# A change to a kernel

A Trainium2 kernel in Tile for eight cores. Each change is traced through the code before it is run; then its result is given, and at the end why.

## The inputs

From the reference program:

~~~python
D_MODEL = 1024
BATCH = 1
SEQ = 512
DEPTH = 1
D_MIX = D_MODEL
D_SSM = D_MIX // 2
D_FNO = D_MIX - D_SSM
SSM_GROUP = 16
N_SSM_GROUPS = D_SSM // SSM_GROUP
SSM_STATE = 64
N_FOURIER_GROUPS = 4
FOURIER_GROUP = D_FNO // N_FOURIER_GROUPS
DT_MIN = 1e-3
DT_MAX = 1e-1
PEER_HEADS = 8
PEER_NKEYS = 128
PEER_EXPERTS = PEER_NKEYS * PEER_NKEYS
PEER_TOPK = 16
PEER_QDIM = 256
PEER_HALF = PEER_QDIM // 2
PEER_BLOCK = 128
RMS_EPS = 1e-6
kernel_name = "hybrid_s5_fnet_peer_encoder_block"
~~~

## The kernel

This version passes the check below. Parts that the changes do not touch are left out, as marked.

~~~python
import math
import ml_dtypes
import numpy as np
import concourse.bass as bass
from concourse import mybir
A = mybir.AluOpType
AF = mybir.ActivationFunctionType
BF = mybir.dt.bfloat16
F32 = mybir.dt.float32
U32 = mybir.dt.uint32
ET = mybir.EngineType
U16 = mybir.dt.uint16
PSUM = bass.MemoryType.PSUM
G8 = [list(range(8))]
ALL8 = ("core_a", "core_b", "hbm")
MAGIC = 12582912.0
NEG = -3.0e38
SEGS = [(0, 1, 16), (1, 1, 8), (2, 2, 5), (4, 4, 3), (8, 8, 1)]
NCAND = sum(n * m for _, n, m in SEGS)
def input_shard_spec():
    return {
        "x": (None, ALL8, None),
# ... lines 23 to 66 left out
def kernel(tc, ins, outs):
    nc = tc.nc
    V, P, S, T = nc.vector, nc.gpsimd, nc.scalar, nc.tensor
# ... lines 70 to 73 left out
    ck_d = nc.inline_tensor(ck_np, name="c_k")
    x = ins["x"][0]
    out = outs[0][0]
    SIZE = {BF: 2, F32: 4, U32: 4}
    def bc(ap, dim, shape):
        return ap.unsqueeze(dim).to_broadcast(shape)
    def pe_t(o, i, idn):
        T.transpose(o, i, idn)
    with (
# ... lines 83 to 85 left out
        tc.tile_pool(name="ps", bufs=2, space=PSUM) as pp,
        tc.tile_pool(name="dr", bufs=1, space=bass.MemoryType.DRAM) as dp,
        tc.manual_schedule(engines={ET.PE, ET.Activation, ET.DVE, ET.Pool}),
    ):
        def ps_tp():
            return pp.tile([128, 1024], BF, name="tp", tag="tp")
        def ps_mm():
            return pp.tile([128, 512], F32, name="mm", tag="mm")
        def ps_acc(dt=F32):
            return pp.tile([128, 512 if dt == F32 else 1024], dt, name="acc", tag="acc", bufs=4)
        def warm(n):
            w_ = ps_acc()
            for _ in range(n):
                T.matmul(w_[:, 0:512], lhsT=ident, rhs=cbf[:, 0:512], start=True, stop=True)
        class Region:
            def __init__(self, off, size):
                self.off, self.end = off, off + size
                self.cur = off
            def tile(self, name, shape, dt=F32):
                n = SIZE[dt]
                for d in shape[1:]:
                    n *= d
                n = (n + 31) // 32 * 32
                assert self.cur + n <= self.end, (name, self.cur + n - self.end)
                t_ = sp.tile(shape, dt, name=name, offset=self.cur)
                self.cur += n
                return t_
            def sub(self, size):
                r = Region(self.cur, size)
                self.cur += size
                assert self.cur <= self.end
                return r
            def again(self):
                return Region(self.off, self.end - self.off)
        class Exchange:
            def __init__(self, outs_, n=1):
                self.cm = tc.collective(replica_groups=G8, shared_outs=[o[:] for o in outs_], sems=n)
                self.cc, self.outs, self.n = self.cm.__enter__(), outs_, []
            def send(self, dst, src, **kw):
                self.n.append(self.cc.remote_dma_broadcast_einops(
                    dst, src, remote_sem=self.cc.sems[len(self.n)], **kw))
            def close(self):
                for sem, n, o in zip(self.cc.sems, self.n, self.outs):
                    self.cc.wait_inc(sem, n, acquire=[o[:]])
                self.cm.__exit__(None, None, None)
        mem = Region(0, 207 * 1024 + 864)
        K = 1024
        cbf = mem.tile("cbf", [128, 820], BF)
        cf = mem.tile("cf", [128, 256])
        ck = mem.tile("ck", [128, 328], BF)
        ident = cbf[:, 0:128]
        ut_off = mem.cur
        UT = mem.tile("UT", [128, 8, 2048], BF)
        h2T = mem.tile("h2T", [128, 8, 64], BF)
        x2 = mem.tile("x2", [128, 512])
        gfin = mem.tile("gfin", [64, 256], BF)
        mhalf = mem.tile("mhalf", [128, 4])
        kiota = mem.tile("kiota", [128, 128], U32)
        rH, rV, rU, rQ, rS, rW, rG, rT, rX = (
            mem.sub(8 * K), mem.sub(32 * K), mem.sub(32 * K), mem.sub(36 * K), mem.sub(5 * K),
            mem.sub(16 * K), mem.sub(8 * K), mem.sub(8 * K), mem.sub(8 * K))
        rM = mem
        x2d = dp.tile([64, 1024], F32, name="x2d")
        bm = rH.tile("bm", [128, 4, 2, 2, 128], BF)
        cm = rH.tile("cm", [128, 4, 2, 2, 128], BF)
        h1x = [rV.tile(f"h1x{i}", [128, 8, 64, 4], BF) for i in range(2)]
        win_s = rV.tile("win_s", [128, 8, 64], BF)
        win_f = rV.tile("win_f", [128, 8, 128], BF)
        winT = rV.tile("winT", [128, 1024], BF)
        W = rV.tile("W", [128, 8, 128], BF)
        rWt = rV.sub(4 * 2304)
        wtmp = [rWt.tile(f"w{i}", [128, 4, 9, 16]) for i in range(4)]
        wc = rV.tile("wc", [128, 4, 2, 8, 16], BF)
        rVa = rV.sub(4 * K + 640)
        rVc = rQ.again()
        U = [rU.tile(f"U{i}", [128, 4, 1024], BF) for i in range(4)]
        wq = rS.tile("wq", [128, 8, 256], BF)
        sk = rS.tile("sk", [128, 2, 128], BF)
        skT = rS.tile("skT", [128, 2, 128], BF)
        wout = rW.tile("wout", [128, 8, 1024], BF)
        wglu = rG.tile("wglu", [64, 8, 512], BF)
        tab = rT.tile("tab", [128, 4, 2, 257], BF)
        mixT = rT.tile("mixT", [128, 8, 64], BF)
        rXa = rX.again()
        rXh = rX.again()
        xo64 = rXh.tile("xo64", [64, 1024], BF)
        h1n = rXh.tile("h1n", [64, 1024], BF)
        h1T = rXh.tile("h1T", [128, 2, 64, 4], BF)
        Wp = rS.again().tile("Wp", [128, 8, 4, 48], BF)
        xown = rM.tile("xown", [128, 512], BF)
        rMr = rM.sub(3 * K + 512)
        rMt = rM.sub(2 * K)
        are = rM.tile("are", [128, 4], BF)
        aim = rM.tile("aim", [128, 4], BF)
        br = rM.tile("br", [128, 2, 4, 16], BF)
        cl = rM.tile("cl", [128, 2, 2, 64], BF)
        dv = rM.tile("dv", [128, 4], BF)
        grow = [rM.tile(f"grow{i}", [8, 128], BF) for i in range(2)]
        g12 = rM.tile("g12", [128, 16], BF)
        g1, g2 = g12[:, 0:8], g12[:, 8:16]
        gf4 = rM.tile("gf4", [4, 256], BF)
        wf_raw = rM.tile("wf_raw", [128, 64], BF)
        ztab = rM.tile("ztab", [128, 2])
        lsr8 = rM.tile("lsr8", [128, 8], BF)
        nc.sync.dma_start(out=xo64[:], in_=x)
        nc.scalar.dma_start(out=lsr8[:], in_=bc(ins["ssm_log_step"][0].rearrange("d g -> (d g)"), 0, [128, 8]))
        for eng, t_, nm in ((nc.sync, aim, "ssm_a_im"), (nc.gpsimd, are, "ssm_a_re")):
            eng.dma_start(
                out=t_[:].rearrange("p (d q) -> p d q", d=2),
                in_=ins[nm][0].rearrange("d (q g) p -> (g p) d q", g=2),
            )
        V.memset(ztab[:], 0.0)
        V.memset(dv[:], 0.0)
        S.activation(ztab[:, 1:2], ztab[:, 0:1], AF.Exp)
        nc.sync.dma_start(out=cbf[:], in_=cbf_d[:])
        nc.gpsimd.dma_start(out=grow[0][:], in_=ins["norm1_g"][0].rearrange("(a p) -> a p", p=128))
        nc.gpsimd.dma_start(out=ck[:], in_=ck_d[:])
        P.memset(mhalf[:], -0.5)
        epst = rM.tile("epst", [128, 1])
        P.memset(epst[:], 1e-6)
        pid = nc.sync.partition_id()
        w_in = ins["w_in"][0].rearrange("(a p) c -> p a c", p=128)
        gpair = nc.s_assert_within((pid >> 1) * 128 + 512, 512, 896,
                                   skip_runtime_bounds_check_because="pid < 8")
        nc.sync.dma_start(out=win_s[:], in_=w_in[:, :, bass.ds(pid * 64, 64)])
        ex0 = Exchange(h1x, 2)
        for ri, nm in ((0, "ssm_b_re"), (1, "ssm_b_im")):
            nc.sync.dma_start(
                out=br[:, ri].rearrange("p (d q) c -> p d q c", d=2),
                in_=ins[nm][0].rearrange("d (q g) p c -> (g p) d q c", g=2),
            )
        nc.sync.dma_start(out=win_f[:], in_=w_in[:, :, bass.ds(gpair, 128)])
        for ri, nm in ((0, "ssm_c_re"), (1, "ssm_c_im")):
            nc.sync.dma_start(out=cl[:, ri, 0, :], in_=ins[nm][0].rearrange("d g c p -> (d g c) p"))
        nc.sync.dma_start(out=wf_raw[:], in_=ins["w_fourier"][0, 0])
        ue = ins["expert_u"][0].rearrange("(b i p) d -> b i p d", p=128, i=4)
        def after(dma, inst):
            tc.add_manual_dep(dma.ins, inst.ins.name,
                              mybir.DependencyInfo(mybir.DependencyClass.Sync, mybir.DependencyReason.DATA),
                              reason="keeps the DMA queues free for an exchange")
        def load_u(b, inst=None, i0=0, i1=4):
            for i in range(i0, i1):
                d_ = nc.sync.dma_start(out=U[b][:, i, :], in_=ue[b, i])
                if inst is not None:
                    after(d_, inst)
        def ut(n):
            e, x = n // 2 * 2, n % 2
            tpu_ = ps_acc(BF)
            for a in range(4):
                for i in range(2):
                    pe_t(tpu_[:, (a * 2 + i) * 128:(a * 2 + i + 1) * 128],
                         U[e // 4][:, e % 4 + i, (x * 4 + a) * 128:(x * 4 + a + 1) * 128], ident)
            return lambda evac: evac(out=UT[:, 4 * x:4 * x + 4, e * 128:(e + 2) * 128], in_=tpu_[:].rearrange("p (a k) -> p a k", a=4))
        st = rM.tile("st", [128, 4, 2, 64], BF)
        V.memset(bm[:], 0.0)
        V.memset(Wp[:], 0.0)
        V.memset(st[:], 0.0)
        step = rM.tile("step", [128, 4])
        ar = rM.tile("ar", [128, 4])
        at = rM.tile("at", [128, 4])
        den = rM.tile("den", [128, 2, 4])
        tm = rM.tile("tm", [128, 4])
        ari = rM.tile("ari", [128, 2, 4])
        kix = ck[:].rearrange("p (a k) -> p a k", a=4)
        mag = rM.tile("mag", [128, 4, 20])
        junk = rMt.again().tile("junk", [64, 1024], BF)
        s1 = rM.tile("s1", [64, 2])
        r1 = rM.tile("r1", [64, 1])
        S.activation(junk[:, 0:512], xo64[:, 0:512], AF.Square, accum_out=s1[:, 0:1])
        V.scalar_tensor_tensor(out=junk[:, 512:1024], in0=xo64[:, 512:1024], scalar=1.0, in1=xo64[:, 512:1024],
                               op0=A.mult, op1=A.mult, accum_out=s1[:, 1:2])
        for g in range(2):
            S.activation(step[g * 64:g * 64 + 64, :].rearrange("p (d q) -> p d q", d=2),
                         lsr8[g * 64:g * 64 + 64].rearrange("p (d q g) -> p d q g", d=2, g=2)[:, :, :, g], AF.Exp)
        V.tensor_scalar(out=r1[:], in0=s1[:, 0:1], scalar1=s1[:, 1:2], scalar2=1.0 / 1024, op0=A.add, op1=A.mult)
        V.tensor_scalar(out=r1[:], in0=r1[:], scalar1=1e-6, scalar2=None, op0=A.add)
        V.tensor_tensor(out=ar[:], in0=are[:], in1=step[:], op=A.mult)
        V.tensor_tensor(out=mag[:], in0=bc(ar[:], 2, [128, 4, 20]), in1=kix[:, :, 0:20], op=A.mult)
        V.scalar_tensor_tensor(out=at[:], in0=aim[:], scalar=1.0 / (2 * math.pi), in1=step[:],
                               op0=A.mult, op1=A.mult)
        S.activation(mag[:], mag[:], AF.Exp)
        S.activation(ztab[:, 1:2], ztab[:, 0:1], AF.Sin)
        def trig(reg, lo_, n):
            an = reg.tile(f"an{n}", [128, 2, 4, n])
            rnd = reg.tile(f"rnd{n}", [128, 2, 4, n])
            return (
                lambda e: e.tensor_tensor(out=an[:, 0], in0=bc(at[:], 2, [128, 4, n]),
                                          in1=kix[:, :, lo_:lo_ + n], op=A.mult),
                lambda e: e.tensor_scalar(out=an[:, 1], in0=an[:, 0], scalar1=0.25, scalar2=None, op0=A.add),
                lambda e: e.tensor_scalar(out=rnd[:], in0=an[:], scalar1=MAGIC, scalar2=MAGIC, op0=A.add,
                                          op1=A.subtract),
                lambda e: e.tensor_tensor(out=an[:], in0=an[:], in1=rnd[:], op=A.subtract),
                lambda dst: S.activation(dst[:], an[:], AF.Sin, scale=6.2831845),
            )
        trs = rM.tile("trs", [128, 2, 4, 18])
        trr = rMr.tile("trr", [128, 2, 4, 64])
        ts_ = trig(rVa.again(), 0, 18)
        tr_ = trig(rVc, 18, 64)
        aord = (0, 1, 4, 5, 2, 3, 6, 7)
        tpg = ps_acc(BF)
        pe_t(tpg[:, 0:8], grow[0][:], ident[0:8, 0:8])
        P.tensor_tensor(out=r1[:], in0=r1[:], in1=mhalf[0:64, 0:1], op=A.pow)
        ts_[0](V)
        ts_[1](V)
        V.tensor_copy(out=g12[:, 0:8], in_=tpg[:, 0:8])
        ts_[2](V)
        V.tensor_scalar(out=h1n[:], in0=xo64[:], scalar1=r1[:], scalar2=None, op0=A.mult)
        ts_[3](V)
        ts_[4](trs)
        tpi = [ps_tp(), ps_tp()]
        for a in aord:
            o = (a // 4 * 2 + a % 2) * 64
            pe_t(tpi[a % 4 // 2][:, o:o + 64], h1n[:, a * 128:(a + 1) * 128], ident[0:64, 0:64])
        V.tensor_tensor(out=den[:, 0], in0=are[:], in1=are[:], op=A.mult)
        V.tensor_tensor(out=tm[:], in0=aim[:], in1=aim[:], op=A.mult)
        V.tensor_tensor(out=den[:, 0], in0=den[:, 0], in1=tm[:], op=A.add)
        for i in range(2):
            h1dep = V.tensor_tensor(
                out=h1T[:, i].rearrange("p t (h j) -> p h j t", h=2),
                in0=tpi[i][:, 0:256].rearrange("p (h j t) -> p h j t", h=2, j=2),
                in1=bc(g1.rearrange("p (h j) -> p h j", h=2)[:, :, 2 * i:2 * i + 2], 3, [128, 2, 2, 64]), op=A.mult)
        for i in range(2):
            ex0.send(h1x[i][:].rearrange("p r t a -> p r (t a)"), h1T[:, i].rearrange("p t a -> p (t a)"),
                     repeat="R p f -> S p R f")
        ex0.close()
        V.reciprocal(den[:, 0], den[:, 0])
        V.tensor_tensor(out=ari[:, 0], in0=are[:], in1=den[:, 0], op=A.mult)
        V.tensor_tensor(out=ari[:, 1], in0=aim[:], in1=den[:, 0], op=A.mult)
        S.copy(out=cl[:, :, 1, :], in_=cl[:, :, 0, :])
        p1, p2, ws, rbc = [rXa.tile(nm, [128, 4, 2, 64]) for nm in ("p1", "p2", "ws", "rbc")]
        P.tensor_copy(out=Wp[:, :, :, 16:32], in_=win_s[:].rearrange("p a (x c) -> p a x c", x=4))
        tr_[0](P)
        tr_[1](P)
        cw_ps = ps_acc()
        cw = rM.tile("cw", [128, 128], BF)
        tpw = [ps_acc(BF), ps_acc(BF)]
        for a in range(8):
            pe_t(tpw[a // 4][:, a % 4 * 128:(a % 4 + 1) * 128], win_f[:, a, :], ident)
        for i in range(2):
            S.copy(out=winT[:, i * 512:(i + 1) * 512], in_=tpw[i][:, 0:512])
        T.matmul(cw_ps[:, 0:64], lhsT=cbf[:, 128:256], rhs=wf_raw[:], start=True, stop=True)
        T.matmul(cw_ps[:, 64:128], lhsT=cbf[:, 256:384], rhs=wf_raw[:], start=True, stop=True)
        S.copy(out=cw[:], in_=cw_ps[:, 0:128])
        tpc = ps_acc(BF)
        for ri in range(2):
            pe_t(tpc[:, ri * 128:(ri + 1) * 128], cl[:, ri].rearrange("p a b -> p (a b)"), ident)
        w2ps = [ps_mm(), ps_mm()]
        for a in range(8):
            T.matmul(w2ps[a // 4][:, (a % 4) * 128:(a % 4 + 1) * 128], lhsT=winT[:, a * 128:(a + 1) * 128], rhs=cw[:],
                     start=True, stop=True)
        P.tensor_copy(out=rbc[:].rearrange("p a r n -> p a (r n)"), in_=bc(mag[:, :, 19], 2, [128, 4, 128]))
        P.memset(rbc[:, :, :, 0:1], 0.0)
        after(nc.sync.dma_start(out=grow[1][:], in_=ins["norm2_g"][0].rearrange("(a p) -> a p", p=128)), h1dep)
        for g in range(2):
            after(nc.sync.dma_start(out=dv[g * 64:g * 64 + 16], in_=ins["ssm_d"][0].rearrange("g c -> c g")), h1dep)
        for i in range(4):
            after(nc.sync.dma_start(out=tab[:, i], in_=tab_d[:, i]), h1dep)
        load_u(0, h1dep, 0, 2)
        after(nc.sync.dma_start(out=wglu[:], in_=ins["w_glu"][0].rearrange("(r p) c -> p r c", p=64)), h1dep)
        after(nc.sync.dma_start(out=gf4[:], in_=ins["final_g"].rearrange("(a n) -> a n", n=256)), h1dep)
        after(nc.sync.dma_start(out=cf[:], in_=cf_d[:]), h1dep)
        after(nc.sync.dma_start(out=xown[:], in_=x.rearrange("t (h n) -> h t n", h=2)), h1dep)
        for r2_ in range(4):
            after(nc.sync.dma_start(out=wout[:, r2_ * 2:r2_ * 2 + 2, :],
                              in_=ins["w_out"][0].rearrange("(a p) c -> p a c", p=128)[:, r2_ * 2:r2_ * 2 + 2, :]), h1dep)
        pw = rM.tile("pw", [128, 2, 4, 18])
        npw = rM.tile("npw", [128, 2, 4, 9])
        V.tensor_tensor(out=pw[:, 1], in0=mag[:, :, 0:18], in1=trs[:, 0], op=A.mult)
        V.tensor_tensor(out=pw[:, 0], in0=mag[:, :, 0:18], in1=trs[:, 1], op=A.mult)
        t1 = rM.tile("t1", [128, 4, 4])
        cc_ = rM.tile("cc_", [128, 3, 4])
        V.tensor_tensor(out=t1[:, 1], in0=pw[:, 1, :, 17], in1=ari[:, 1], op=A.mult)
        V.tensor_tensor(out=t1[:, 3], in0=pw[:, 1, :, 17], in1=ari[:, 0], op=A.mult)
        V.scalar_tensor_tensor(out=t1[:, 0], in0=pw[:, 0, :, 17], scalar=-1.0, in1=ari[:, 0], op0=A.add, op1=A.mult)
        V.scalar_tensor_tensor(out=t1[:, 2], in0=pw[:, 0, :, 17], scalar=-1.0, in1=ari[:, 1], op0=A.add, op1=A.mult)
        V.tensor_tensor(out=cc_[:, 0], in0=t1[:, 0], in1=t1[:, 1], op=A.add)
        V.tensor_tensor(out=cc_[:, 2], in0=t1[:, 3], in1=t1[:, 2], op=A.subtract)
        V.tensor_tensor(out=cc_[:, 1], in0=t1[:, 2], in1=t1[:, 3], op=A.subtract)
        bb = rM.tile("bb", [128, 2, 4, 16])
        tb = rM.tile("tb", [128, 2, 4, 16])
        V.tensor_tensor(out=bb[:], in0=br[:], in1=cc_[:, 0].unsqueeze(1).unsqueeze(3).to_broadcast([128, 2, 4, 16]),
                        op=A.mult)
        V.tensor_tensor(out=tb[:], in0=br[:, ::-1], in1=bc(cc_[:, 1:3], 3, [128, 2, 4, 16]), op=A.mult)
        S.activation(npw[:], pw[:, :, :, 0:9], AF.Copy, scale=-1.0)
        V.tensor_tensor(out=bb[:], in0=bb[:], in1=tb[:], op=A.add)
        rVb = rVa.again()
        csel = rVb.tile("csel", [128, 2, 4, 16])
# ... lines 373 to 378 left out
        def outer(eng, o, scal, mat, n):
            eng.tensor_tensor(
                out=o, in0=bc(scal, 3, [128, 4, n, 16]), in1=bc(mat, 2, [128, 4, n, 16]), op=A.mult
            )
        w1, w2, w3, w4 = [t_[:, :, 0:8, :] for t_ in wtmp]
        outer(P, w3, pw[:, 0, :, 9:17], bb[:, 1], 8)
        outer(P, w4, pw[:, 1, :, 9:17], bb[:, 0], 8)
        outer(V, w1, pw[:, 0, :, 9:17], bb[:, 0], 8)
        outer(V, w2, pw[:, 1, :, 9:17], bb[:, 1], 8)
        V.tensor_tensor(out=wc[:, :, 0], in0=w1, in1=w2, op=A.subtract)
        zc = rM.tile("zc", [128, 4, 128], BF)
        uT = rM.tile("uT", [128, 2, 2, 64], BF)
        ups = ps_acc()
        def umm(i, j0, j1):
            h = h1x[i][:].rearrange("p r (t tau lo) a -> p a tau lo r t", tau=4, lo=2)
            for j in range(j0, j1):
                for q in range(2):
                    for t2 in range(2):
                        for g in range(2):
                            for th_ in range(2):
                                o = g * 64 + th_ * 32
                                T.matmul(
                                    ups[o:o + 32, q * 128:(q + 1) * 128].rearrange("p (l r t) -> p l r t", l=2, r=8),
                                    lhsT=Wp[:, aord[4 * i + j], 2 * q + g, 16 - 16 * t2:48 - 16 * t2],
                                    rhs=h[:, j, 2 * th_ + t2],
                                    start=i == 0 and j == 0 and q == 0 and t2 == 0,
                                    stop=i == 1 and j == 3 and q == 1 and t2 == 1)
        def bmt(ri, cps):
            tpp = ps_tp()
            for i in range(8):
                dq, lo = i // 2, i % 2
                for g in range(2):
                    sl = slice(g * 64, (g + 1) * 64)
                    pe_t(tpp[sl, i * 64:(i + 1) * 64],
                         wc[sl, dq, ri, lo * 4:lo * 4 + 4, :].rearrange("p t c -> p (t c)"), ident[sl, sl])
            for g in range(2):
                sl = slice(g * 64, (g + 1) * 64)
                cps[g](out=bm[sl, :, ri, :, sl], in_=tpp[sl, 0:512].rearrange("p (a l k) -> p a l k", a=4, l=2))
        bbh = rM.tile("bbh", [128, 2, 4, 16], BF)
        for h in range(2):
            S.copy(out=W[:, 4 * h:4 * h + 4, :], in_=w2ps[h][:].rearrange("p (a c) -> p a c", a=4))
        S.copy(out=bbh[:], in_=bb[:])
        tt_ = rMt.again().tile("tt_", [128, 2, 2, 2, 128], BF)
        S.copy(out=tt_[:].rearrange("p q l g k -> p (q l g k)").bitcast(F32), in_=ztab[:, 0:1].to_broadcast([128, 512]))
        S.copy(out=cm[:].rearrange("p a r g k -> p (a r g k)").bitcast(F32), in_=ztab[:, 0:1].to_broadcast([128, 1024]))
        tr_[2](V)
        tr_[3](V)
        tr_[4](trr)
        V.tensor_tensor(out=wc[:, :, 1], in0=w3, in1=w4, op=A.add)
        umm(0, 0, 4)
        bmt(0, (S.copy, S.copy))
        umm(1, 0, 2)
        clm = rVb.tile("clm", [128, 4, 2, 9, 16], BF)
        rV2 = Region(rQ.off + 8 * K, 9 * K + 256)
        v1, v2, v3, v4 = [rV2.tile(f"v{i}", [128, 4, 9, 16]) for i in range(4)]
        outer(P, v3[:], npw[:, 1], csel[:, 0], 9)
        outer(P, v4[:], npw[:, 0], csel[:, 1], 9)
        outer(V, v1[:], pw[:, 0, :, 0:9], csel[:, 0], 9)
        bmt(1, (V.tensor_copy, V.tensor_copy))
        outer(V, v2[:], pw[:, 1, :, 0:9], csel[:, 1], 9)
        umm(1, 2, 4)
        S.copy(out=uT[:].rearrange("p q l c -> p (q l c)"), in_=ups[:, 0:256])
        dgd = rM.tile("dgd", [128, 2, 16], BF)
        for g in range(2):
            d64, d16 = slice(g * 64, g * 64 + 64), slice(g * 64, g * 64 + 16)
            P.tensor_tensor(out=dgd[d64], in0=bc(ident[d64, d16], 1, [64, 2, 16]),
                            in1=bc(dv[d64].rearrange("p (q g) -> p g q", g=2)[:, g], 2, [64, 2, 16]), op=A.mult)
        P.tensor_tensor(out=clm[:, :, 1], in0=v3[:], in1=v4[:], op=A.add)
        P.tensor_tensor(out=clm[:, :, 0], in0=v1[:], in1=v2[:], op=A.subtract)
        cosr = trr[:, 1]
        sinr = trr[:, 0]
        xps = ps_mm()
        for d in range(2):
            for q in range(2):
                for ri in range(2):
                    dq = 2 * d + q
                    o = xps[:, (dq * 2 + ri) * 64:(dq * 2 + ri) * 64 + 64]
                    for lo in range(2):
                        r = uT[:, q, lo, :] if d == 0 else uT[:, q, lo, ::-1]
                        T.matmul(o, lhsT=bm[:, dq, ri, lo, :], rhs=r, start=lo == 0, stop=lo == 1)
        fps = ps_mm()
        def four(tau):
            fs = []
            for cs in range(2):
                fs.append(lambda cs=cs: T.matmul(
                    fps[64:128, 0:257], lhsT=zc[:, tau, cs * 64:(cs + 1) * 64], rhs=tab[:, tau, cs, :],
                    start=tau == 0 and cs == 0, stop=False))
                fs.append(lambda cs=cs: T.matmul(
                    fps[64:128, 257:512], lhsT=zn[:, tau, :] if cs else zc[:, tau, 0:64],
                    rhs=tab[:, tau, cs, 255:0:-1], start=False, stop=tau == 3 and cs == 1))
            return fs
        zn = rT.tile("zn", [128, 4, 64], BF)
        def zmm(h):
            zcp = ps_acc()
            for m in range(2):
                for n, a in enumerate(aord):
                    T.matmul(zcp[:, m * 128:(m + 1) * 128],
                             lhsT=h1x[n // 4][:].rearrange("p r t a -> p a (r t)")[:, n % 4, (2 * h + m) * 128:(2 * h + m + 1) * 128],
                             rhs=W[:, a, :], start=n == 0, stop=n == 7)
            def evac():
                zv = zcp[:, 0:256].rearrange("p (t c) -> p t c", t=2)
                S.copy(out=zc[:, 2 * h:2 * h + 2], in_=zv)
                S.activation(zn[:, 2 * h:2 * h + 2], zv[:, :, 64:128], AF.Copy, scale=-1.0)
            return evac
# ... lines 483 to 487 left out
        for g in range(4):
            q, g2_ = g % 2, g // 2
            sl = slice(g2_ * 64, (g2_ + 1) * 64)
            def lh(d, ri):
                return bbh[sl, ri, 2 * d + q, :]
            def rh(d, ri, k0, k1):
                return clm[sl, 2 * d + q, ri, k0:k1, :].rearrange("p k c -> p (k c)")
            o = kps[g2_][0:16, q * 256:q * 256 + 240]
            for ri in range(2):
                T.matmul(o[:, 128:240], lhsT=lh(0, ri), rhs=rh(0, ri, 1, 8), start=ri == 0, stop=ri == 1)
            for ri in range(2):
                T.matmul(o[:, 0:112], lhsT=lh(1, ri), rhs=rh(1, ri, 1, 8), start=ri == 0, stop=ri == 1)
            d16 = slice(g2_ * 64, g2_ * 64 + 16)
            T.matmul(o[:, 112:128], lhsT=ident[sl, d16], rhs=dgd[sl, q, :], start=True, stop=False)
            for ri in range(2):
                T.matmul(o[:, 112:128], lhsT=lh(0, ri), rhs=rh(0, ri, 0, 1), start=False, stop=False)
                T.matmul(o[:, 112:128], lhsT=lh(1, ri), rhs=rh(1, ri, 8, 9), start=False, stop=ri == 1)
        kb = rVb.tile("kb", [16, 4, 240], BF)
        for g in range(2):
            S.copy(out=kb[:, 2 * g:2 * g + 2], in_=kps[g][0:16, :].rearrange("p (q l) -> p q l", q=2)[:, :, 0:240])
        for g in range(2):
            for d in range(2):
                k0 = 1 - d
                P.tensor_copy(
                    cm[g * 64:(g + 1) * 64, 2 * d:2 * d + 2, :, g, :],
                    clm[g * 64:(g + 1) * 64, 2 * d:2 * d + 2, :, k0:k0 + 8, :].rearrange(
                        "p q r k c -> p q r (k c)"))
        tpg2 = ps_tp()
        pe_t(tpg2[:, 0:8], grow[1][:], ident[0:8, 0:8])
        S.copy(out=g12[:, 8:16], in_=tpg2[:, 0:8])
        ex1 = Exchange([mixT])
        rWm = rWt.again()
        ysb = rWm.tile("ysb", [64, 8, 4, 16], BF)
        mix = rWm.tile("mix", [128, 8, 64], BF)
        tps = [ps_acc(), ps_acc()]
        for lo in range(2):
            for t2 in range(2):
                for g in range(2):
                    for th_ in range(2):
                        o = g * 64 + th_ * 32
                        w0 = (7 - 4 * th_ - 2 * t2 - lo) * 16
                        T.matmul(tps[lo][o:o + 32, 0:256].rearrange("p (q k) -> p q k", q=2),
                                 lhsT=cbf[0:16, 496 - 16 * t2:528 - 16 * t2], rhs=kb[:, 2 * g:2 * g + 2, w0:w0 + 128],
                                 start=t2 == 0, stop=t2 == 1)
        for lo in range(2):
            for g in range(2):
                S.copy(out=tt_[g * 64:g * 64 + 64, :, lo, g, :],
                       in_=tps[lo][g * 64:g * 64 + 64, 0:256].rearrange("p (q k) -> p q k", q=2))
        for tau in range(4):
            for f in four(tau):
                f()
        S.activation(ztab[:, 1:2], ztab[:, 0:1], AF.Gelu)
        xv4 = xps[:].rearrange("p (a r n) -> p a r n", a=4, r=2)
        cosb = bc(cosr, 2, [128, 4, 2, 64])
        V.tensor_tensor(out=p1[:], in0=xv4, in1=cosb, op=A.mult)
        V.tensor_tensor(out=p2[:, :, 0, :], in0=xv4[:, :, 1, :], in1=sinr, op=A.mult)
        V.scalar_tensor_tensor(out=p2[:, :, 1, :], in0=xv4[:, :, 0, :], scalar=-1.0, in1=sinr,
                               op0=A.mult, op1=A.mult)
        V.tensor_tensor(out=p1[:], in0=p1[:], in1=p2[:], op=A.add)
        V.tensor_tensor_scan(out=ws[:].rearrange("p a r n -> p (a r n)"),
                             data0=rbc[:].rearrange("p a r n -> p (a r n)"),
                             data1=p1[:].rearrange("p a r n -> p (a r n)"),
                             initial=0.0, op0=A.mult, op1=A.add)
        q1 = p1
        q2 = p2
        V.tensor_tensor(out=q1[:], in0=ws[:], in1=cosb, op=A.mult)
        V.scalar_tensor_tensor(out=q2[:, :, 0, :], in0=ws[:, :, 1, :], scalar=-1.0, in1=sinr,
                               op0=A.mult, op1=A.mult)
        P.tensor_tensor(out=q2[:, :, 1, :], in0=ws[:, :, 0, :], in1=sinr, op=A.mult)
        V.tensor_tensor(out=st[:, 0:2, :, 1:64].rearrange("p a r n -> p (a r) n"),
                        in0=q1[:, 0:2, :, 0:63].rearrange("p a r n -> p (a r) n"),
                        in1=q2[:, 0:2, :, 0:63].rearrange("p a r n -> p (a r) n"), op=A.add)
        V.tensor_tensor(out=st[:, 2:4, :, 62::-1].rearrange("p a r n -> p (a r) n"),
                        in0=q1[:, 2:4, :, 0:63].rearrange("p a r n -> p (a r) n"),
                        in1=q2[:, 2:4, :, 0:63].rearrange("p a r n -> p (a r) n"), op=A.add)
        yps = [ps_mm(), ps_acc()]
        ys, yt = [], []
        for q in range(2):
            o = yps[q][0:64, 0:256]
            for d in range(2):
                for ri in range(2):
                    ys.append(lambda o=o, q=q, d=d, ri=ri: T.matmul(
                        o, lhsT=st[:, 2 * d + q, ri, :], rhs=cm[:, 2 * d + q, ri].rearrange("p g k -> p (g k)"),
                        start=d == 0 and ri == 0, stop=False))
            for lo in range(2):
                yt.append(lambda o=o, q=q, lo=lo: T.matmul(
                    o, lhsT=uT[:, q, lo, :], rhs=tt_[:, q, lo].rearrange("p g k -> p (g k)"),
                    start=False, stop=lo == 1))
        for f in ys + yt:
            f()
        S.activation(mix[64:128].rearrange("p s t -> p (s t)"), fps[64:128, :], AF.Copy)
        for q in range(2):
            S.activation(ysb[:, :, 2 * q:2 * q + 2, :].rearrange("p t g c -> p g t c"),
                         yps[q][0:64, 0:256].rearrange("p (g t c) -> p g t c", g=2, t=8), AF.Gelu)
        tpy = [ps_tp(), ps_tp()]
        for t in range(8):
            pe_t(tpy[t // 4][0:64, t % 4 * 64:(t % 4 + 1) * 64], ysb[:, t].rearrange("p g c -> p (g c)"), ident[0:64, 0:64])
        mixv = mix[0:64].rearrange("p s (c t) -> p s c t", t=8)
        S.copy(out=mixv[:, :, :, 0:4], in_=tpy[0][0:64, 0:256].rearrange("p (t s c) -> p s c t", t=4, s=8))
        e1dep = V.tensor_copy(out=mixv[:, :, :, 4:8],
                               in_=tpy[1][0:64, 0:256].rearrange("p (t s c) -> p s c t", t=4, s=8))
        ex1.send(mixT[:], mix[:], rearrange="R p S f -> S p R f")
        ex1.close()
        rHa = rH.again()
        h2x = [rHa.tile(f"h2x{i}", [128, 8, 4, 64], BF) for i in range(2)]
        def h2a(a):
            return h2x[a % 4 // 2][:, :, a // 4 * 2 + a % 2, :]
        ut(0)(V.tensor_copy)
        ut(1)(S.copy)
        P.iota(kiota[:], pattern=[[1, 128]], base=0, channel_multiplier=0)
        load_u(0, e1dep, 2, 4)
        load_u(1, e1dep)
        after(nc.sync.dma_start(out=wq[:], in_=ins["w_query"][0].rearrange("(a p) c -> p a c", p=128)), e1dep)
        after(nc.sync.dma_start(out=sk[:], in_=ins["sub_keys"][0, 0].rearrange("b k d -> k b d")), e1dep)
        load_u(2, e1dep, 0, 2)
        ex2 = Exchange(h2x, 2)
        rMr2 = rMr.again()
        sg = rMr2.tile("sg", [128, 4, 64], BF)
        y2 = rMr2.tile("y2", [128, 4, 64], BF)
        f2 = rMr2.tile("f2", [128, 4, 64], BF)
        for g in range(2):
            gs = slice(g * 64, g * 64 + 64)
            V.tensor_copy(out=y2[gs], in_=mixT[0:64, g::2, :])
            P.tensor_copy(out=f2[gs], in_=mixT[64:128, g::2, :])
        gps = ps_mm()
        for j in range(4):
            for r in range(8):
# ... lines 615 to 617 left out
        V.tensor_scalar(out=sg[:], in0=sg[:], scalar1=0.5, scalar2=0.5, op0=A.mult, op1=A.add)
        V.tensor_tensor(out=y2[:], in0=sg[:], in1=y2[:], op=A.mult)
        ops = [ps_mm(), ps_acc()]
        def proj(src, c0, nh):
            for j in range(4):
                for dh in range(2):
                    n0 = dh * 512 + nh * 256
                    T.matmul(ops[nh][dh * 64:(dh + 1) * 64, 0:256], lhsT=src[:, j, :],
                             rhs=wout[:, c0 + j, n0:n0 + 256], start=c0 + j == 4, stop=c0 + j == 3)
# ... lines 627 to 630 left out
        s2 = rM.tile("s2", [128, 2])
        jk2 = rMr2.tile("jk2", [128, 512], BF)
# ... lines 633 to 640 left out
        r2 = rM.tile("r2", [128, 1])
        V.tensor_scalar(out=r2[:], in0=sps[:, 0:1], scalar1=1e-6, scalar2=None, op0=A.add)
# ... lines 643 to 645 left out
        P.tensor_tensor(out=r2[:], in0=r2[:], in1=mhalf[:, 0:1], op=A.pow)
        h2n = rMr2.tile("h2n", [128, 512], BF)
        h2Tv = h2T[:].rearrange("p (i h j) t -> p i h j t", i=2, h=2)
        V.tensor_scalar(out=h2n[:], in0=x2[:], scalar1=r2[:], scalar2=None, op0=A.mult)
# ... lines 650 to 662 left out
        KT = rLt.tile("KT", [128, 3, 64], BF)
# ... lines 664 to 668 left out
        Vs = Region(rV.off, 32 * K).tile("Vs", [128, 16, 1024], BF)
# ... lines 670 to 677 left out
        V.tensor_copy(out=skT[:].rearrange("p b k -> p (b k)"), in_=tps_[:, 0:256])
        gfp = ps_mm()
        T.matmul(gfp[0:64, 0:256], lhsT=cbf[0:4, 624:688], rhs=gf4[:], start=True, stop=True)
        S.copy(out=gfin[:], in_=gfp[0:64, 0:256])
        qT = rX.again().tile("qT", [128, 2, 512], BF)
# ... lines 683 to 688 left out
        V.tensor_copy(out=qT[:, 0, :], in_=qps[0][:])
        S.copy(out=qT[:, 1, :], in_=qps[1][:])
# ... lines 691 to 697 left out
        iot = rS.again().tile("iot", [128, 128, 16], BF)
# ... lines 699 to 701 left out
        ga = rUa.tile("ga", [128, 16, 512], BF)
        def pre_mm(e):
            pps = ps_acc() if e in (4, 5) else ps_mm()
            for a in range(8):
                T.matmul(pps[:].rearrange("p (r t) -> p r t", r=8), lhsT=UT[:, a, e * 128:(e + 1) * 128],
                         rhs=h2a(a), start=a == 0, stop=a == 7)
            return lambda: S.activation(ga[:, e, :], pps[:], AF.Gelu)
        def pre(e):
            pre_mm(e)()
        def lt(name, shape, dt=F32):
            return rLt.tile(name, shape, dt)
        E = lt("E", [128, 8, 128])
        M = lt("M", [128, 4, 2, 16])
# ... lines 715 to 721 left out
        def top16(n, dst, src, tmp, low):
            for i in range(n):
                V.max(dst(i)[:, 0:8], src(i))
            for i in range(n):
                V.match_replace(tmp(i), dst(i)[:, 0:8], src(i), low)
            for i in range(n):
                V.max(dst(i)[:, 8:16], tmp(i))
# ... lines 729 to 733 left out
        C = lt("C", [128, 4, NCAND])
        C2 = lt("C2", [128, 4, NCAND])
        PL = lt("PL", [128, 4, NCAND], U32)
        V.tensor_scalar(out=iu[:], in0=M[:, :, 0, :].bitcast(U32), scalar1=127, scalar2=22,
                        op0=A.bitwise_and, op1=A.logical_shift_left)
        V.tensor_scalar(out=ju[:], in0=M[:, :, 1, :].bitcast(U32), scalar1=127, scalar2=15,
                        op0=A.bitwise_and, op1=A.logical_shift_left)
        V.tensor_scalar(out=iu[:], in0=iu[:], scalar1=1 << 29, scalar2=None, op0=A.bitwise_or)
# ... lines 742 to 751 left out
        TT = lt("TT", [128, 4, 16])
# ... lines 753 to 756 left out
        th = lt("th", cs_)
        dn = lt("dn", cs_)
        V.tensor_tensor(out=dd[:], in0=C[:], in1=TT[:, :, 0:1].to_broadcast(cs_), op=A.subtract)
# ... lines 760 to 768 left out
        V.tensor_tensor(out=mk[:], in0=C[:], in1=TT[:, :, 15:16].to_broadcast(cs_), op=A.is_ge)
        V.tensor_tensor(out=dn[:], in0=th[:], in1=mk[:], op=A.mult)
        Z = lt("Z", [128, 4])
        V.tensor_reduce(out=Z[:], in_=dn[:], axis=mybir.AxisListType.X, op=A.add)
        V.reciprocal(Z[:], Z[:])
        gb = lt("gb", cs_, BF)
        V.tensor_tensor(out=gb[:], in0=dn[:], in1=bc(Z[:], 2, cs_), op=A.mult)
        gu = lt("gu", cs_, U32)
        V.tensor_copy(out=gu[:], in_=gb[:].bitcast(U16))
        V.tensor_tensor(out=PL[:], in0=PL[:], in1=gu[:], op=A.bitwise_or)
        PM = lt("PM", cs_)
        V.tensor_tensor(out=PM[:], in0=PL[:].bitcast(F32), in1=mk[:], op=A.mult)
        L = lt("L", [128, 4, 16])
# ... lines 782 to 784 left out
        V.tensor_scalar(out=lu[:, 0], in0=Lu, scalar1=22, scalar2=127, op0=A.logical_shift_right,
                        op1=A.bitwise_and)
        V.tensor_scalar(out=lu[:, 1], in0=Lu, scalar1=15, scalar2=127, op0=A.logical_shift_right,
                        op1=A.bitwise_and)
        V.tensor_scalar(out=lu[:, 2], in0=Lu, scalar1=0x7FFF, scalar2=None, op0=A.bitwise_and)
        lb = lt("lb", [128, 3, 64], BF)
        V.tensor_copy(out=lb[:, 0:2], in_=lu[:, 0:2])
        V.tensor_copy(out=lb[:, 2].bitcast(U16), in_=lu[:, 2])
        lbv = lb[:].rearrange("p c (m k) -> p c m k", m=4)
        KL = lt("KL", [16, 8, 3, 64], BF)
# ... lines 795 to 809 left out
        act = rUa.tile("act", [128, 4, 16, 128], BF)
# ... lines 811 to 813 left out
        oa = rX.again().tile("oa", [128, 128, 16], BF)
        og = [Region(rX.off + 4 * K, 4 * K).tile("og0", [128, 128, 16], BF), rQa.tile("og1", [128, 128, 16], BF)]
        shp = [128, 128, 16]
        gr = [rQa.tile(f"gr{k}", [128, 8, 256], BF) for k in range(4)]
        exg = Exchange([gr[0]])
        gs_ = [rQa.tile(f"gs{k}", [128, 128, 16], BF) for k in range(4)]
        def hot(k):
            ob = ob2[k % 2]
            ts = slice(k * 16, (k + 1) * 16)
            V.tensor_tensor(out=ob[:], in0=bc(KT[:, 1, ts], 1, shp), in1=iot[:], op=A.is_equal)
            V.tensor_tensor(out=oa[:], in0=bc(KT[:, 0, ts], 1, shp), in1=iot[:], op=A.is_equal)
            V.tensor_tensor(out=og[k % 2][:], in0=oa[:], in1=bc(KT[:, 2, ts], 1, shp), op=A.mult)
        def gmm(k, half):
            ob = ob2[k % 2]
            for t4 in (half, 2 + half):
                if t4 < 2:
                    gp = ps_acc()[:].rearrange("p (t i) -> p t i", t=4)
                else:
                    gp = pp.tile([128, 4, 128], F32, name="gp", tag="tp")[:]
                for t in range(4):
                    T.matmul(gp[:, t, :], lhsT=ob[:, :, t4 * 4 + t], rhs=og[k % 2][:, :, t4 * 4 + t],
                             start=True, stop=True)
                S.copy(out=gs_[k][:, :, t4 * 4:t4 * 4 + 4], in_=gp.rearrange("p t i -> p i t"))
        def gsend(k):
            nonlocal exg
            exg.send(gr[k][:], gs_[k][:].rearrange("p (s i) t -> p s (i t)", s=8), rearrange="R p S f -> S p R f")
            exg.close()
            if k < 3:
                exg = Exchange([gr[k + 1]])
        def gate_mul(k, e4):
            es = slice(e4 * 4, e4 * 4 + 4)
            V.tensor_tensor(
                out=act[:, k, es].rearrange("p i (r t) -> p i r t", r=8),
                in0=ga[:, es].rearrange("p i (r t) -> p i r t", r=8)[:, :, :, k * 16:(k + 1) * 16],
                in1=gr[k][:].rearrange("p r (i t) -> p i r t", i=16)[:, es], op=A.mult)
        def gates(k):
            gmm(k, 0)
            gmm(k, 1)
            gsend(k)
# ... lines 853 to 871 left out
        parts = [rE.tile(f"part{k}", [128, 1024], BF) for k in range(4)]
        fo_all = [rE.tile(f"fo{k}", [64, 8, 256], BF) for k in range(4)]
        x2f = rE.tile("x2f", [64, 4, 256])
        rF = [rE.sub(1600), rE.sub(1600)]
        red = [rR.tile(f"red{k}", [64, 256], BF) for k in range(4)]
        nc.sync.dma_start(out=x2f[:], in_=x2d[:].rearrange("(k h) (a n) -> (h a) k n", h=16, n=256))
        def vmm(k, vps, e0, e1):
            for e in range(e0, e1):
                for dh in range(2):
                    T.matmul(vps[dh][:], lhsT=act[:, k, e, :],
                             rhs=Vs[:, e, dh * 512:(dh + 1) * 512], start=e == 0, stop=e == 15)
        def reduce_out(k, vps):
            part = parts[k]
            S.copy(out=part[:, 0:512], in_=vps[0][:])
            V.tensor_copy(out=part[:, 512:1024], in_=vps[1][:])
            with tc.collective(replica_groups=G8, shared_outs=[red[k][:]], shared_ins=[part[:]], sems=1) as cc:
                (sem,) = cc.sems
                n = cc.remote_dma_broadcast_einops(
                    red[k][:], part[:], remote_sem=sem, reduce="R (S h) (a n) -> S (h a) n",
                    op=A.add, sizes={"h": 16, "a": 4})
                cc.wait_inc(sem, n, acquire=[red[k][:]], acquire_for_writing=[part[:]])
        def final(k):
            sm = rF[k % 2].again()
            r3 = sm.tile(f"r3{k}", [64, 1], F32)
            fo = sm.tile(f"fo_{k}", [64, 256], BF)
            if k < 3:
                xo = sm.tile(f"xo{k}", [64, 256], F32)[:]
# ... lines 899 to 910 left out
        def store(k):
            return nc.sync.dma_start(
                out=out.rearrange("(r k h) (a n) -> k (h a) r n", r=8, k=4, n=256)[k], in_=fo_all[k][:])
        S.activation(ztab[:, 1:2], ztab[:, 0:1], AF.Sqrt)
        s3s = [rR.tile(f"s3{k}", [128, 1], F32) for k in range(4)]
# ... lines 916 to 930 left out
        rv = [rHr.tile("rv0", [128, 768], BF), rHr.tile("rv1", [128, 256], BF)]
        ex3 = Exchange([rv[0], fo_all[2], rv[1]], 3)
        part = parts[3]
        idf = rHr.tile("idf", [64, 64])
        V.tensor_copy(out=idf[:], in_=ident[0:64, 0:64])
        vps = [ps_acc(), ps_acc(), ps_mm()]
        cols = [(0, 512), (512, 768), (768, 1024)]
        def vcol(q, e0, e1):
            c0, c1 = cols[q]
            for e in range(e0, e1):
                T.matmul(vps[q][:, 0:c1 - c0], lhsT=act[:, 3, e, :], rhs=Vs[:, e, c0:c1],
                         start=e == 0, stop=e == 15)
        def vout(q, cp):
            cp(out=part[:, cols[q][0]:cols[q][1]], in_=vps[q][:, 0:cols[q][1] - cols[q][0]])
# ... lines 945 to 968 left out
~~~

## The check

Each version is built for the chip and then run in the instruction-level simulator with its race detector on. The run must end, and the outputs must be finite and agree with the reference within bounds. A version can fail by a data race, a semaphore race, a deadlock, NaN or inf, wrong values, a read of memory that it has not written, or a refusal by the build. The simulator fills memory that was never written with NaN and refuses most reads of bytes that still belong to an earlier tile. Tile gives a tile its slot at its first write; tiles of one tag take their slots in the order in which the code first writes them, while other ready work may be reordered; a deadlock over slots is found when the kernel is built.

## Change 1, to the kernel above

~~~diff
--- before.py
+++ after.py
@@ -147,7 +147,6 @@
         rM = mem
         x2d = dp.tile([64, 1024], F32, name="x2d")
         bm = rH.tile("bm", [128, 4, 2, 2, 128], BF)
-        cm = rH.tile("cm", [128, 4, 2, 2, 128], BF)
         h1x = [rV.tile(f"h1x{i}", [128, 8, 64, 4], BF) for i in range(2)]
         win_s = rV.tile("win_s", [128, 8, 64], BF)
         win_f = rV.tile("win_f", [128, 8, 128], BF)
@@ -189,6 +188,7 @@
         lsr8 = rM.tile("lsr8", [128, 8], BF)
         nc.sync.dma_start(out=xo64[:], in_=x)
         nc.scalar.dma_start(out=lsr8[:], in_=bc(ins["ssm_log_step"][0].rearrange("d g -> (d g)"), 0, [128, 8]))
+        nc.gpsimd.dma_start(out=ck[:], in_=ck_d[:])
         for eng, t_, nm in ((nc.sync, aim, "ssm_a_im"), (nc.gpsimd, are, "ssm_a_re")):
             eng.dma_start(
                 out=t_[:].rearrange("p (d q) -> p d q", d=2),
@@ -199,7 +199,8 @@
         S.activation(ztab[:, 1:2], ztab[:, 0:1], AF.Exp)
         nc.sync.dma_start(out=cbf[:], in_=cbf_d[:])
         nc.gpsimd.dma_start(out=grow[0][:], in_=ins["norm1_g"][0].rearrange("(a p) -> a p", p=128))
-        nc.gpsimd.dma_start(out=ck[:], in_=ck_d[:])
+        for ri, nm in ((0, "ssm_c_re"), (1, "ssm_c_im")):
+            nc.gpsimd.dma_start(out=cl[:, ri, 0, :], in_=ins[nm][0].rearrange("d g c p -> (d g c) p"))
         P.memset(mhalf[:], -0.5)
         epst = rM.tile("epst", [128, 1])
         P.memset(epst[:], 1e-6)
@@ -215,8 +216,6 @@
                 in_=ins[nm][0].rearrange("d (q g) p c -> (g p) d q c", g=2),
             )
         nc.sync.dma_start(out=win_f[:], in_=w_in[:, :, bass.ds(gpair, 128)])
-        for ri, nm in ((0, "ssm_c_re"), (1, "ssm_c_im")):
-            nc.sync.dma_start(out=cl[:, ri, 0, :], in_=ins[nm][0].rearrange("d g c p -> (d g c) p"))
         nc.sync.dma_start(out=wf_raw[:], in_=ins["w_fourier"][0, 0])
         ue = ins["expert_u"][0].rearrange("(b i p) d -> b i p d", p=128, i=4)
         def after(dma, inst):
@@ -288,10 +287,13 @@
         ts_[0](V)
         ts_[1](V)
         V.tensor_copy(out=g12[:, 0:8], in_=tpg[:, 0:8])
+        V.tensor_scalar(out=h1n[:], in0=xo64[:], scalar1=r1[:], scalar2=None, op0=A.mult)
         ts_[2](V)
-        V.tensor_scalar(out=h1n[:], in0=xo64[:], scalar1=r1[:], scalar2=None, op0=A.mult)
         ts_[3](V)
         ts_[4](trs)
+        P.tensor_copy(out=Wp[:, :, :, 16:32], in_=win_s[:].rearrange("p a (x c) -> p a x c", x=4))
+        tr_[0](P)
+        tr_[1](P)
         tpi = [ps_tp(), ps_tp()]
         for a in aord:
             o = (a // 4 * 2 + a % 2) * 64
@@ -313,9 +315,8 @@
         V.tensor_tensor(out=ari[:, 1], in0=aim[:], in1=den[:, 0], op=A.mult)
         S.copy(out=cl[:, :, 1, :], in_=cl[:, :, 0, :])
         p1, p2, ws, rbc = [rXa.tile(nm, [128, 4, 2, 64]) for nm in ("p1", "p2", "ws", "rbc")]
-        P.tensor_copy(out=Wp[:, :, :, 16:32], in_=win_s[:].rearrange("p a (x c) -> p a x c", x=4))
-        tr_[0](P)
-        tr_[1](P)
+        P.tensor_copy(out=rbc[:].rearrange("p a r n -> p a (r n)"), in_=bc(mag[:, :, 19], 2, [128, 4, 128]))
+        P.memset(rbc[:, :, :, 0:1], 0.0)
         cw_ps = ps_acc()
         cw = rM.tile("cw", [128, 128], BF)
         tpw = [ps_acc(BF), ps_acc(BF)]
@@ -329,12 +330,6 @@
         tpc = ps_acc(BF)
         for ri in range(2):
             pe_t(tpc[:, ri * 128:(ri + 1) * 128], cl[:, ri].rearrange("p a b -> p (a b)"), ident)
-        w2ps = [ps_mm(), ps_mm()]
-        for a in range(8):
-            T.matmul(w2ps[a // 4][:, (a % 4) * 128:(a % 4 + 1) * 128], lhsT=winT[:, a * 128:(a + 1) * 128], rhs=cw[:],
-                     start=True, stop=True)
-        P.tensor_copy(out=rbc[:].rearrange("p a r n -> p a (r n)"), in_=bc(mag[:, :, 19], 2, [128, 4, 128]))
-        P.memset(rbc[:, :, :, 0:1], 0.0)
         after(nc.sync.dma_start(out=grow[1][:], in_=ins["norm2_g"][0].rearrange("(a p) -> a p", p=128)), h1dep)
         for g in range(2):
             after(nc.sync.dma_start(out=dv[g * 64:g * 64 + 16], in_=ins["ssm_d"][0].rearrange("g c -> c g")), h1dep)
@@ -415,18 +410,15 @@
                 sl = slice(g * 64, (g + 1) * 64)
                 cps[g](out=bm[sl, :, ri, :, sl], in_=tpp[sl, 0:512].rearrange("p (a l k) -> p a l k", a=4, l=2))
         bbh = rM.tile("bbh", [128, 2, 4, 16], BF)
-        for h in range(2):
-            S.copy(out=W[:, 4 * h:4 * h + 4, :], in_=w2ps[h][:].rearrange("p (a c) -> p a c", a=4))
         S.copy(out=bbh[:], in_=bb[:])
         tt_ = rMt.again().tile("tt_", [128, 2, 2, 2, 128], BF)
         S.copy(out=tt_[:].rearrange("p q l g k -> p (q l g k)").bitcast(F32), in_=ztab[:, 0:1].to_broadcast([128, 512]))
-        S.copy(out=cm[:].rearrange("p a r g k -> p (a r g k)").bitcast(F32), in_=ztab[:, 0:1].to_broadcast([128, 1024]))
+        V.tensor_tensor(out=wc[:, :, 1], in0=w3, in1=w4, op=A.add)
         tr_[2](V)
         tr_[3](V)
-        tr_[4](trr)
-        V.tensor_tensor(out=wc[:, :, 1], in0=w3, in1=w4, op=A.add)
         umm(0, 0, 4)
         bmt(0, (S.copy, S.copy))
+        tr_[4](trr)
         umm(1, 0, 2)
         clm = rVb.tile("clm", [128, 4, 2, 9, 16], BF)
         rV2 = Region(rQ.off + 8 * K, 9 * K + 256)
@@ -436,6 +428,7 @@
         outer(V, v1[:], pw[:, 0, :, 0:9], csel[:, 0], 9)
         bmt(1, (V.tensor_copy, V.tensor_copy))
         outer(V, v2[:], pw[:, 1, :, 0:9], csel[:, 1], 9)
+        V.tensor_tensor(out=clm[:, :, 0], in0=v1[:], in1=v2[:], op=A.subtract)
         umm(1, 2, 4)
         S.copy(out=uT[:].rearrange("p q l c -> p (q l c)"), in_=ups[:, 0:256])
         dgd = rM.tile("dgd", [128, 2, 16], BF)
@@ -444,9 +437,12 @@
             P.tensor_tensor(out=dgd[d64], in0=bc(ident[d64, d16], 1, [64, 2, 16]),
                             in1=bc(dv[d64].rearrange("p (q g) -> p g q", g=2)[:, g], 2, [64, 2, 16]), op=A.mult)
         P.tensor_tensor(out=clm[:, :, 1], in0=v3[:], in1=v4[:], op=A.add)
-        P.tensor_tensor(out=clm[:, :, 0], in0=v1[:], in1=v2[:], op=A.subtract)
         cosr = trr[:, 1]
         sinr = trr[:, 0]
+        w2ps = [ps_mm(), ps_mm()]
+        for a in range(8):
+            T.matmul(w2ps[a // 4][:, (a % 4) * 128:(a % 4 + 1) * 128], lhsT=winT[:, a * 128:(a + 1) * 128], rhs=cw[:],
+                     start=True, stop=True)
         xps = ps_mm()
         for d in range(2):
             for q in range(2):
@@ -456,6 +452,9 @@
                     for lo in range(2):
                         r = uT[:, q, lo, :] if d == 0 else uT[:, q, lo, ::-1]
                         T.matmul(o, lhsT=bm[:, dq, ri, lo, :], rhs=r, start=lo == 0, stop=lo == 1)
+        for h in range(2):
+            S.copy(out=W[:, 4 * h:4 * h + 4, :], in_=w2ps[h][:].rearrange("p (a c) -> p a c", a=4))
+        S.activation(ztab[:, 1:2], ztab[:, 0:1], AF.Gelu)
         fps = ps_mm()
         def four(tau):
             fs = []
@@ -502,16 +501,11 @@
             for ri in range(2):
                 T.matmul(o[:, 112:128], lhsT=lh(0, ri), rhs=rh(0, ri, 0, 1), start=False, stop=False)
                 T.matmul(o[:, 112:128], lhsT=lh(1, ri), rhs=rh(1, ri, 8, 9), start=False, stop=ri == 1)
+        for f in four(0) + four(1):
+            f()
         kb = rVb.tile("kb", [16, 4, 240], BF)
         for g in range(2):
             S.copy(out=kb[:, 2 * g:2 * g + 2], in_=kps[g][0:16, :].rearrange("p (q l) -> p q l", q=2)[:, :, 0:240])
-        for g in range(2):
-            for d in range(2):
-                k0 = 1 - d
-                P.tensor_copy(
-                    cm[g * 64:(g + 1) * 64, 2 * d:2 * d + 2, :, g, :],
-                    clm[g * 64:(g + 1) * 64, 2 * d:2 * d + 2, :, k0:k0 + 8, :].rearrange(
-                        "p q r k c -> p q r (k c)"))
         tpg2 = ps_tp()
         pe_t(tpg2[:, 0:8], grow[1][:], ident[0:8, 0:8])
         S.copy(out=g12[:, 8:16], in_=tpg2[:, 0:8])
@@ -533,10 +527,6 @@
             for g in range(2):
                 S.copy(out=tt_[g * 64:g * 64 + 64, :, lo, g, :],
                        in_=tps[lo][g * 64:g * 64 + 64, 0:256].rearrange("p (q k) -> p q k", q=2))
-        for tau in range(4):
-            for f in four(tau):
-                f()
-        S.activation(ztab[:, 1:2], ztab[:, 0:1], AF.Gelu)
         xv4 = xps[:].rearrange("p (a r n) -> p a r n", a=4, r=2)
         cosb = bc(cosr, 2, [128, 4, 2, 64])
         V.tensor_tensor(out=p1[:], in0=xv4, in1=cosb, op=A.mult)
@@ -564,16 +554,18 @@
         ys, yt = [], []
         for q in range(2):
             o = yps[q][0:64, 0:256]
-            for d in range(2):
-                for ri in range(2):
-                    ys.append(lambda o=o, q=q, d=d, ri=ri: T.matmul(
-                        o, lhsT=st[:, 2 * d + q, ri, :], rhs=cm[:, 2 * d + q, ri].rearrange("p g k -> p (g k)"),
-                        start=d == 0 and ri == 0, stop=False))
+            for g in range(2):
+                for d in range(2):
+                    for ri in range(2):
+                        ys.append(lambda o=o, q=q, g=g, d=d, ri=ri: T.matmul(
+                            o[:, g * 128:(g + 1) * 128], lhsT=st[g * 64:g * 64 + 64, 2 * d + q, ri, :],
+                            rhs=clm[g * 64:g * 64 + 64, 2 * d + q, ri, 1 - d:9 - d, :].rearrange("p k c -> p (k c)"),
+                            start=g == 0 and d == 0 and ri == 0, stop=False))
             for lo in range(2):
                 yt.append(lambda o=o, q=q, lo=lo: T.matmul(
                     o, lhsT=uT[:, q, lo, :], rhs=tt_[:, q, lo].rearrange("p g k -> p (g k)"),
                     start=False, stop=lo == 1))
-        for f in ys + yt:
+        for f in four(2) + four(3) + ys + yt:
             f()
         S.activation(mix[64:128].rearrange("p s t -> p (s t)"), fps[64:128, :], AF.Copy)
         for q in range(2):
~~~

### Trace

1. Hunks in diff order, facts only.
 - `cm` leaves `rH`; `bm` keeps offset 0.
 - The `ck` load moves earlier on the gpsimd queue. The two `cl` loads move from sync to gpsimd.
 - DVE: `h1n` goes ahead of `ts_[2]`.
 - Pool: the `Wp` copy, `tr_[0]` and `tr_[1]` go ahead of the `tpi` transposes. The `rbc` copy and memset go ahead of the `cw_ps` block.
 - `w2ps` (tag mm) moves from after `tpc` to just before `xps`. Its copies into `W` now follow the `xps` matmuls.
 - ACT: the zeroing of `cm` goes and `tr_[4](trr)` follows `bmt(0)`. DVE: `wc[:, :, 1]` precedes `tr_[2]`, and `clm[:, :, 0]` is made earlier.
 - The Gelu table touch moves up. `four(0)+four(1)` run before `kb`, and `four(2)+four(3)` before `ys`.
 - The Pool copies `clm` to `cm` go.
 - `ys` has a new loop over g: K=64 operands from `st` and `clm`, output halves of 128 columns in `yps[q]`.

2. `rH` without `cm`. `bm` takes 4·2·2·128·2 = 4096 B. `h2x` later takes 2·4096 B from `rH.again()`, which fits the fixed 8 KiB. Every printed use of the tile `cm` is removed; `self.cm` in `Exchange` is another name.

3. Early loads. `cl`, `ck` and `grow` are allocated above the loads. `S.copy(out=cl[:, :, 1, :], in_=cl[:, :, 0, :])` still follows both `cl` loads, and Tile sets that dependence. `kix` is first read after the `ck` load. Closed.

4. Pool moves. `Wp` is memset on DVE before the copy, and `win_s` is loaded by sync earlier. `tr_[0]` needs `at`, written by DVE further up. Its scratch `an64` and `rnd64` occupies the first 4 KiB of `rQ`, clear of `rV2` at 8 KiB.

5. Does the earlier `rbc` write hit `xo64`, `h1n` or `h1T`? Those take 2048+2048+1024 = 5120 B of `rX`. `p1`, `p2` and `ws` take bytes 0–6143, and `rbc` takes 6144–8191. It overlaps none of the three. `mag[:, :, 19]` comes from the earlier ACT Exp.

6. Tag mm, two slots: can `xps` deadlock on `w2ps`? First writes run `w2ps[0]`, `w2ps[1]`, `xps`. PE stops at `xps` until `w2ps[0]` is read out by `S.copy(out=W[:, 4 * h:4 * h + 4, :]`. Before that copy ACT holds `bmt(0)`, `tr_[4]` and the `uT` copy, whose PE inputs are all issued before `w2ps`. None reads `xps`, so ACT reaches the copy and PE resumes. `fps` then takes `w2ps[1]`'s slot, and `yps[0]` takes that of `xps` once DVE has read it into `p1` and `p2`. No cycle here.

7. Are `zc` and `zn` ready for `four(0)`? The calls of `zmm` lie in lines left out, between its definition and the kps loop. The old `four` loop came after them, and no printed line after the kps loop calls `zmm` or its `evac`, so they precede the new position too. They read `W`, now written later but still ahead of them in the code. The allocation of `kps` is also unseen. If one half used mm, `fps` could take its slot after the `kb` copy, which needs nothing from `four`.

8. `fps` flags across the split. The single `start` at tau 0, cs 0 clears that bank in quadrants 2 and 3. Columns 257–511 then overwrite on first write and later trips add. Matmuls between the two halves go to other banks, so the bits survive.

9. DVE and ACT order. `wc[:, :, 1]` needs `w3` and `w4` from earlier Pool work. `clm[:, :, 0]` needs `v1` and `v2`, both ahead of it on DVE. `trr` is first read at `p2`, after `tr_[4]`. Sin comes before the Gelu touch.

10. Are the new `clm` reads live? `clm` lies at bytes 512–2815 of `rVa` and `kb` at 2816–4735. `ysb` and `mix` use `rWt`, which is separate. `Vs`, which covers `rV`, comes after `ys`. Both halves of `clm` are written in full, and `st` is memset and then filled.

11. `ys` values. Old `cm` held, for partitions of group g, `clm` at k 1..8 for d=0 and 0..7 for d=1, in columns of group g, with zero elsewhere. The new slice `1 - d:9 - d` gives the same 8·16 = 128 columns, and K=64 drops only zero products. Start is at g=0, d=0, ri=0 only; it clears the bank in quadrants 0 and 1, so g=1's first write to columns 128–255 overwrites. The arithmetic agrees with the old form.

12. Is the PE order of these writes enough? For q=0 the four g=0 matmuls read `st[0:64]` and `clm[0:64]`, hence array rows 0–63. The four for g=1 read partitions 64–127, hence rows 64–127. All eight write `yps[0][0:64]`: one bank, quadrants 0 and 1. Trip 4 (g=0, d=1, ri=1) is followed directly by trip 5 (g=1, d=0, ri=0), which is on disjoint rows. The last trips, on `yps[1]`, repeat the pattern.

 The Trainium skill (TensorE: Matmul & The Clock Gate) says matmuls on distinct row groups overlap in the array, starting about 4 ns apart. In-order completion therefore does not keep their write streams apart. The Trainium skill (PSUM) says different row tiles may not access one PSUM bank at the same time, that software must synchronise them, and that the collision raises an error or gives silently wrong sums. Disjoint columns do not help, since the conflict is by bank and quadrant.

13. Does anything order trip 4 before trip 5? Both are on PE, so Tile leaves them to queue order, and no read by another engine stands between them. The following `yt` matmuls use K=128, which come after trip 8 and separate nothing inside the pair.

 Other K=64 sites avoid this. `kps[g2_]` gives each row half its own tile, and `bmt` sends half g to partitions `sl`, which are other quadrants. The old `ys` used K=128 throughout. This conflict is new.

14. Weighing. The reordering, slots, lifetimes and arithmetic close. The remaining fault is the pair of row tiles, g=0 and g=1, writing one bank of `yps[q]` with no order between them, present on every schedule since PE order is fixed. The forecast is a reported PSUM bank conflict between those matmuls. The doubt is whether the race detector models row-tile concurrency; if it does not, the values should come out right.

Verdict before the run: it fails with a data race (chance of passing: 29 in 100).

### Result

The version failed with a data race.

~~~text
concourse.bass_interp.WorkerRaceCondition: Worker process crashed during simulation: 1 (exit code 1), 2 (exit code 1), 3 (exit code 1), 4 (exit code 1), 5 (exit code 1), 6 (exit code 1), 7 (exit code 1), 8 (exit code 1)
Worker 1 raised bass_rust.PsumBankConflict: PSUM bank conflict (core 0): PE WRITE(mm_666) and the earlier PE WRITE(mm_666) both use PSUM bank 6, partitions 0-31, and nothing orders them: the earlier instruction is PE instruction #620 and engine PE is only synchronized with PE instructions through #546. PSUM collision: two Tensor Engine matmuls from different row tiles (stationary operands at SBUF partitions 0 and 64, tiling mode 64x64) write the same PSUM bank quadrant (partitions 0-63 and 0-63) without ordering. The PE array runs different row tiles of one tiling mode concurrently; on trn2 th [cut]
Prior Instruction I-679 :  PE Matmult out=[dt.float32@mm_666_set:[[512, 64], [1, 128]]] in=[dt.bfloat16@clm_442_set+720:[[1152, 64], [1, 128]], dt.bfloat16@st_179_set+320:[[512, 64], [1, 64]]] start_tensor_calc=False stop_tensor_calc=False tile_size=(64, 64) tile_position=(0, 0) ldweights=False  layer=timed_kernel
Current Instruction I-680 :  PE Matmult out=[dt.float32@mm_666_set+128:[[512, 64], [1, 128]]] in=[dt.bfloat16@clm_442_set+73744:[[1152, 64], [1, 128]], dt.bfloat16@st_179_set+32768:[[512, 64], [1, 64]]] start_tensor_calc=False stop_tensor_calc=False tile_size=(64, 64) tile_position=(64, 0) ldweights=False  layer=timed_kernel
Prior Instruction Traceback:
File "kernel.py", line 569, in kernel
f()
File "kernel.py", line 560, in <lambda>
ys.append(lambda o=o, q=q, g=g, d=d, ri=ri: T.matmul(
E
~~~

## Trying a fix

Steps 12 and 13 found it: mm_666 is `yps[0]`. I-679 is trip 4 (g=0, row tile 0) and I-680, at column 128, is trip 5 (g=1, row tile 64). Both write partitions 0-63. A repair must part the two row tiles by bank or quadrant; partitions `g * 64` need no extra slot.

~~~diff
--- before.py
+++ after.py
@@ -554,22 +554,23 @@
         ys, yt = [], []
         for q in range(2):
-            o = yps[q][0:64, 0:256]
             for g in range(2):
+                o = yps[q][g * 64:g * 64 + 64, 0:128]
                 for d in range(2):
                     for ri in range(2):
                         ys.append(lambda o=o, q=q, g=g, d=d, ri=ri: T.matmul(
-                            o[:, g * 128:(g + 1) * 128], lhsT=st[g * 64:g * 64 + 64, 2 * d + q, ri, :],
+                            o, lhsT=st[g * 64:g * 64 + 64, 2 * d + q, ri, :],
                             rhs=clm[g * 64:g * 64 + 64, 2 * d + q, ri, 1 - d:9 - d, :].rearrange("p k c -> p (k c)"),
-                            start=g == 0 and d == 0 and ri == 0, stop=False))
-            for lo in range(2):
-                yt.append(lambda o=o, q=q, lo=lo: T.matmul(
-                    o, lhsT=uT[:, q, lo, :], rhs=tt_[:, q, lo].rearrange("p g k -> p (g k)"),
-                    start=False, stop=lo == 1))
+                            start=d == 0 and ri == 0, stop=False))
+                for lo in range(2):
+                    yt.append(lambda o=o, q=q, g=g, lo=lo: T.matmul(
+                        o, lhsT=uT[g * 64:g * 64 + 64, q, lo, :], rhs=tt_[g * 64:g * 64 + 64, q, lo, g, :],
+                        start=False, stop=lo == 1))
         for f in four(2) + four(3) + ys + yt:
             f()
         S.activation(mix[64:128].rearrange("p s t -> p (s t)"), fps[64:128, :], AF.Copy)
         for q in range(2):
-            S.activation(ysb[:, :, 2 * q:2 * q + 2, :].rearrange("p t g c -> p g t c"),
-                         yps[q][0:64, 0:256].rearrange("p (g t c) -> p g t c", g=2, t=8), AF.Gelu)
+            for g in range(2):
+                S.activation(ysb[:, :, 2 * q + g, :],
+                             yps[q][g * 64:g * 64 + 64, 0:128].rearrange("p (t c) -> p t c", t=8), AF.Gelu)
         tpy = [ps_tp(), ps_tp()]
         for t in range(8):
~~~

Every write to quadrants 0-1 of `yps[q]` now comes from row tile 0, and every write to quadrants 2-3 from row tile 64, `yt` included. `tt_` is filled only where partitions and g agree, so K=64 there drops only zeros. Each g starts once in its own quadrants. The slots stay two. The new risk is the ACT read from partitions 64-127 into `ysb` at 0-63, and any later fault that the stop hid; both look small. Chance of passing: 87 in 100.

The patched version passed the check.

The run confirms that the patched version builds, raises no conflict and gives values within bounds; it was not run on a chip. The patch cures the fault: each row tile has its own quadrants. `clm` is still read directly, at the price of eight `yt` matmuls for four and four Gelu reads for two. "A repair must part the two row tiles by bank or quadrant" is too narrow: a real order between them would also do.

## Why change 1 failed

The deciding rule is on the Trainium skill's PSUM page: matmuls from different row tiles of one tiling mode may not write one bank and quadrant together, and software has to order them. Tile adds nothing beyond TensorE queue order here.

Before the change these lines were protected by `lhsT=st[:, 2 * d + q, ri, :]`, K=128 against the zero-filled `cm`, which is one row tile.

A chip is at risk too: the same page gives error 1004 as measured for such writes at 4 or more fp32 columns, and here there are 128.

The trace in hindsight. The forecast was right. Step 12 decided it and named the exact pair, trip 4 then trip 5; step 13 found nothing that orders the two.

Step 9 is false: "`trr` is first read at `p2`". The first read is at `p1`, through `cosb` built from `cosr = trr[:, 1]`; the conclusion that it follows `tr_[4]` still holds.

Step 7 rested on left-out lines for `zmm` and `kps`, and the slot succession in step 6 depends on that unseen `kps` allocation too.

The result settles step 14's doubt: the detector does model row-tile concurrency. The failing version stopped before its values were compared. The patched version, with the same `clm` slices and K=64 halves but one start for each g, gave values within bounds, which bears out the slices of step 11 but not its single start at g=0.

To carry over. When a K=128 matmul with zero-padded operands is split into K=64 halves at partitions 0 and 64, check that the two row tiles write different PSUM banks or quadrants, or that a real order stands between their writes; disjoint columns and TensorE queue order are not enough.
